# A change to a kernel

A Trainium2 kernel in raw Bass. Each change is traced through the code before it is run; then its result is given, and at the end why.

## The inputs

From the reference program:

~~~python
D_MODEL = 1024
BATCH = 1
SEQ = 1024
DEPTH = 1
DEC_BATCH = 8
DEC_SEQ = 1
PAST_LEN = 2048
PAGE_SIZE = 128
N_HEADS = 16
HEAD_DIM = 64
N_KV_HEADS = 4
GROUP = N_HEADS // N_KV_HEADS
ATTN_WIDTH = N_HEADS * HEAD_DIM
KV_WIDTH = N_KV_HEADS * HEAD_DIM
WINDOW = 128
ATTN_BLOCK = WINDOW
ATTN_SCALE = HEAD_DIM ** -0.5
NEG_BIG = -1e30
SGU_CHUNK = 128
SGU_WIDTH = D_MODEL
SGU_GROUPS = 8
SGU_GROUP_DIM = SGU_WIDTH // SGU_GROUPS
D_FF = 4 * D_MODEL
EPS = 1e-6
IN_SIZES = (SGU_WIDTH, SGU_WIDTH, ATTN_WIDTH, KV_WIDTH, KV_WIDTH, D_MODEL, D_MODEL)
IN_WIDTH = sum(IN_SIZES)
IN_OFFSETS = tuple(int(o) for o in np.cumsum(IN_SIZES)[:-1])
kernel_name = "hybrid_gated_sgu_swa_decoder_step"
_drawn_inputs = setup_inputs
def setup_inputs(seed: int = 0) -> dict:
    key = jax.random.key(seed)
    ks = jax.random.split(key, 20)
    nrm = lambda k, shape, scale: jax.random.normal(k, shape, jnp.float32) * scale
    gain = lambda k, shape: 1.0 + nrm(k, shape, 0.02)
    cache_shape = (DEPTH, DEC_BATCH, WINDOW, N_KV_HEADS, HEAD_DIM)
    return {
        "x_prompt": nrm(ks[0], (BATCH, SEQ, D_MODEL), 1.0),
        "x_sample": nrm(ks[1], (DEC_BATCH, DEC_SEQ, D_MODEL), 1.0),
        "cache_k_win": nrm(ks[2], cache_shape, 1.0),
        "cache_v_win": nrm(ks[3], cache_shape, 1.0),
        "ln1_g": gain(ks[4], (DEPTH, D_MODEL)),
        "w_in": nrm(ks[5], (DEPTH, D_MODEL, IN_WIDTH), D_MODEL ** -0.5),
        "sgu_norm_g": gain(ks[6], (DEPTH, SGU_WIDTH)),
        "sgu_w": nrm(ks[7], (DEPTH, SGU_GROUPS, SGU_CHUNK, SGU_CHUNK), 0.5 * SGU_CHUNK ** -0.5),
        "sgu_b": 1.0 + nrm(ks[8], (DEPTH, SGU_GROUPS, SGU_CHUNK), 0.1),
        "attn_sinks": nrm(ks[9], (DEPTH, N_HEADS), 1.0),
        "w_oa": nrm(ks[10], (DEPTH, SGU_WIDTH, D_MODEL), SGU_WIDTH ** -0.5),
        "w_ob": nrm(ks[11], (DEPTH, ATTN_WIDTH, D_MODEL), ATTN_WIDTH ** -0.5),
        "w_out": nrm(ks[12], (DEPTH, D_MODEL, D_MODEL), D_MODEL ** -0.5),
        "ln2_g": gain(ks[13], (DEPTH, D_MODEL)),
        "w_up": nrm(ks[14], (DEPTH, D_MODEL, D_FF), D_MODEL ** -0.5),
        "w_down": nrm(ks[15], (DEPTH, D_FF, D_MODEL), D_FF ** -0.5),
        "lnf_g": gain(ks[16], (D_MODEL,)),
    }
def setup_inputs(seed=0):
    import zlib
    import numpy as np
    out = dict(_drawn_inputs(seed))
    spreads = {}
    factors = {'ln1_g': 2.717, 'sgu_norm_g': 19.523, 'ln2_g': 3.099, 'lnf_g': 23.461, 'attn_sinks': 5.943}
    for name, (base, spread) in spreads.items():
        noise = np.random.default_rng([zlib.crc32(name.encode()), seed]).standard_normal(out[name].shape)
        drawn = base * np.exp(spread * noise) if base else spread * noise
        out[name] = __import__('jax').numpy.asarray(drawn.astype(out[name].dtype))
    for name, factor in factors.items():
        out[name] = (out[name] * factor).astype(out[name].dtype)
    return out
~~~

## The kernel

This version passes the check below. Parts that the changes do not touch are left out, as marked.

~~~python
from contextlib import ExitStack
import concourse.bass as bass
from concourse import mybir
from concourse.alu_op_type import AluOpType as ALU
F32 = mybir.dt.float32
F32R = mybir.dt.float32r
ACT = mybir.ActivationFunctionType
ds = bass.ds
class Chain:
    def __init__(self, eng, sem):
        self.eng, self.sem, self.n, self.local, self.outer = eng, sem, 0, 0, []
    def link(self, instruction):
# ... lines 13 to 19 left out
        before, per = self.outer.pop()
        assert self.local == per, self.local
        self.n, self.local = before + turns * per, 0
def build_trunk(nc, x_prompt, x_sample, cache_k, cache_v, ln1_g, w_in, sgu_norm_g, sgu_w, sgu_b,
                sinks, w_oa, w_ob, w_out, ln2_g, w_up, w_down, lnf_g,
                y_prompt, y_sample, k_win_p, v_win_p, k_win_s, v_win_s, sgu_v_s, x_keep, xn_keep, h_keep):
    P = 128
    SEQ, D = x_prompt.shape[1], x_prompt.shape[2]
    NB = x_sample.shape[0]
    T = SEQ + NB
    NT = 3
    TN = T // NT
    KT = D // P
    NBLK = SEQ // P
    NTOK = NBLK + 1
    W, NG, HD = cache_k.shape[2], cache_k.shape[3], cache_k.shape[4]
    H = sinks.shape[1]
    HPG = H // NG
# ... lines 38 to 41 left out
    ROWS = [P] * NBLK + [NB]
    assert T == NT * TN and TN <= 512 and W == P and HD == 64 and HPG == 4 and GS == KT and NB * H == P
    OU, OV, OQ = 0, D, 2 * D
    OK = OQ + H * HD
    OVA = OK + NG * HD
    OGA = OVA + NG * HD
    OGB = OGA + D
    w_in, w_oa, w_ob, w_out = w_in[0], w_oa[0], w_ob[0], w_out[0]
# ... lines 50 to 57 left out
    with ExitStack() as ctx:
        at = [(nc.sbuf_base + 31) // 32 * 32]
        def region(nbytes):
            start = at[0]
            at[0] += (nbytes + 31) // 32 * 32
            assert at[0] <= nc.sbuf_usable_end, at[0]
            return start
        def place(name, shape, dt, offset):
            return nc.alloc_sbuf_tensor_at(name, shape, dt, offset=offset)
# ... lines 67 to 71 left out
        ACTB = KT * T * 4
        r_0, r_0b, r_1, r_2, r_3 = (region(ACTB) for _ in range(5))
        xn_hi = place("xn_hi", [P, KT, T], F32R, r_0)
        xn_lo = place("xn_lo", [P, KT, T], F32R, r_0b)
        gate = place("gate", [P, KT, T], F32, r_0)
        xf = place("xf", [P, KT, T], F32, r_0)
        gf_row = place("gf_row", [P, D], F32, r_0)
        x_stage = place("x_stage", [P, NTOK, D], F32, r_1)
        b_all = place("b_all", [P, KT, T], F32, r_1)
        xn = place("xn", [P, KT, T], F32, r_1)
        h_t = place("h_t", [P, KT, T], F32, r_1)
        sq_acc = place("sq_acc", [P, 2, T], F32, r_1 + 4 * KT // 2 * T)
        r_f = place("r_f", [P, KT, T], F32, r_1)
        y_junk = place("y_junk", [P, 2, D // 2], F32, r_1)
        q_st, k_hi, k_lo, v_dup = [], [], [], []
        for par, r_ in enumerate((r_2, r_3)):
            q_st.append(place(f"q_st{par}", [P, HPG, T], F32R, r_))
            k_hi.append(place(f"k_hi{par}", [P, T], F32R, r_ + 4 * HPG * T))
            k_lo.append(place(f"k_lo{par}", [P, T], F32R, r_ + 4 * (HPG + 1) * T))
            v_dup.append(place(f"v_dup{par}", [P, NBLK, HD], F32, r_ + 4 * (HPG + 2) * T))
        o = 4 * (HPG + 2) * T + 8 * NBLK * HD
        assert o + 4 * T <= ACTB
# ... lines 94 to 100 stand in the diff
        x_t = place("x_t", [P, KT, T], F32, r_3)
        y_t = place("y_t", [P, YS, D], F32, r_3)
        CB = NB * NG * HD * 4
        ck = place("ck", [P, NB, NG * HD], F32, r_3)
        cv = place("cv", [P, NB, NG * HD], F32, r_3 + CB)
# ... lines 106 to 108 left out
        prod_t = place("prod_t", [HD, NB, H], F32, o + 512)
        dbias = place("dbias", [P, W + 1], F32, o + 1024)
        dprob = place("dprob", [P, W + 2], F32, o + 1024 + 544)
        dp_t = place("dp_t", [P, NB, H], F32, o + 2624)
        dself = place("dself", [P, P], F32, o + 3136)
        d_o = place("d_o", [HD, NB, H], F32, o + 3648)
        assert o + 4160 <= r_3 + 8 * KT // 2 * T // 2 + 4 * (KT // 2 * P) * 4 + 4 * P
        r_raw, r_whi, r_wlo = (region(2 * KT * P * 4) for _ in range(3))
# ... lines 117 to 122 stand in the diff
        MW = MH * P
        wbuf = [place(f"wbuf{n}", [P, MH, MW], F32, at_) for n, at_ in enumerate(
            (r_3 + 8 * MH * HT + 4 * MH * MW + 4 * NB * HPG, r_3 + 8 * MH * HT, r_0b, r_0b + 4 * MH * MW, r_raw))]
        t_0 = place("t_0", [P, MH, HT], F32, r_0b + 8 * MH * MW)
        t_1 = place("t_1", [P, MH, HT], F32, r_0b + 8 * MH * MW + 4 * MH * HT)
        gv_row = place("gv_row", [P, D], F32, r_0b + 8 * MH * MW)
        bb = place("bb", [P, GS, P], F32, r_0b + 8 * MH * MW + 4 * D)
        vn = place("vn", [P, 2, D], F32, r_0b + 8 * MH * MW + 4 * MH * HT)
        wp_hi = place("wp_hi", [P, 2, MH, 2 * P], F32R, r_whi)
# ... lines 132 to 138 left out
        nsink_g = sb("nsink_g", [P, HPG])
        slope_row, nsink_row = sb("slope_row", [P, 1]), sb("nsink_row", [P, 1])
        nmax, den, rden = (sb(n, [P, 2, HPG]) for n in ("nmax", "den", "rden"))
        dstat = sb("dstat", [P, 4])
        r_dec = region(4 * NB * H + 4 * NG * NB)
        q_dec = place("q_dec", [HD, NB, H], F32, r_dec)
        k_dec, v_dec = place("k_dec", [HD, NG, NB], F32, r_dec + 4 * NB * H), sb("v_dec", [HD, NG, NB])
        wt_dec = place("wt_dec", [NB, GS, NB], F32, r_dec)
        wt00 = place("wt00", [NB, GS], F32, r_dec + 4 * NB * H)
        r_s = region(4 * T + 8 * MH * HT)
        dist8 = place("dist8", [P, 2 * P], F32, r_s)
        abias = place("abias", [P, HPG, 2 * P], F32, r_s + 1024)
        SW = 2 * P + 1
        prob = place("prob", [P, 2, HPG, SW], F32, r_s + 1024 + 8 * HPG * P)
        o = r_s + 1024 + 8 * HPG * P + 8 * HPG * SW
        kv_t = [kv_t0, place("kv_t1", [P, T], F32, o)]
        kv_tail = place("kv_tail", [P, 2, 2 * HD], F32, o + 4 * T)
        assert o + 4 * T + 16 * HD <= at[0]
        wt = place("wt", [P, GS, P], F32, r_s)
        sgu_raw = place("sgu_raw", [P, GS, P], F32, r_s + 4 * T)
        sq_tmp = place("sq_tmp", [P, 2, HT], F32, r_s)
# ... lines 160 to 170 stand in the diff
        def by3(ap):
            return ap.rearrange("p (b t) -> p b t", b=NT)
        def toks(t):
            return slice(t * P, t * P + ROWS[t])
        def sem(name):
            return ctx.enter_context(nc.semaphore(name))
        w_loaded = [sem("w_loaded0"), sem("w_loaded1")]
        w_hi_ready, w_split = sem("w_hi_ready"), sem("w_split")
        job_done = sem("job_done")
        bank_done, bank_hi, bank_free, gate_free = sem("bank_done"), sem("bank_hi"), sem("bank_free"), sem("gate_free")
# ... lines 181 to 184 left out
        sq_done, rstd_done, rstd_spread = sem("sq_done"), sem("rstd_done"), sem("rstd_spread")
        xt_done, xt_moved, xt_moved_v, x_kept = (sem(n) for n in ("xt_done", "xt_moved", "xt_moved_v", "x_kept"))
        xg_done, xn_ready, xhi_done, xn_done = sem("xg_done"), sem("xn_ready"), sem("xhi_done"), sem("xn_done")
# ... lines 188 to 198 left out
        dbias_ready = sem("dbias_ready")
        nsink_ready = sem("nsink_ready")
        sgu_in, sgu_masked, wt_turned, wt_ready = sem("sgu_in"), sem("sgu_masked"), sem("wt_turned"), sem("wt_ready")
# ... lines 202 to 208 stand in the diff
        res_in = {(kh, th): sem(f"res_in{kh}{th}") for kh in range(2) for th in range(2)}
        sq_ready, sq_added = sem("sq_ready"), sem("sq_added")
        ss_ready, var_ready, rs_ready, rb_ready, rb_moved = (sem(n) for n in ("ss_ready", "var_ready", "rs_ready", "rb_ready", "rb_moved"))
# ... lines 212 to 235 left out
        w_of = [(w_ob, 0, 0), (w_in, 0, OV), (w_in, 0, OU), (w_in, 0, OGA), (w_oa, 0, 0), (w_out, 0, 0)]
        for c in range(NC):
            w_of += [(w_up, 0, c * D), (w_down, c * D, 0)]
        def banks_at(u):
            if u < 0:
                return [NT * 3 - 1, NT * 3]
# ... lines 242 to 298 left out
        def finished(g, w):
            return [(g - 1, 7)] * (w == 0 and g > 0) + [(g, m) for m in FIN.get(w, ())]
# ... lines 301 to 305 left out
        def _(sp):
            for t in range(NBLK):
                sp.dma_start(x_stage[:, t, :], x_prompt[0, t * P:(t + 1) * P, :]).then_inc(x_in[t], 16)
            sp.dma_start(x_stage[0:NB, NBLK, :], x_sample[:, 0, :]).then_inc(x_in[NBLK], 16)
            def load(j, s, two):
                sp.wait_ge(w_split, j + 1)
                for dst, src in two:
                    sp.dma_start(dst, src).then_inc(w_loaded[s], 16)
            def load_block(j, s, w, row, col):
                halves = w[ds(row, D), ds(col, P)].rearrange("(two k p) n -> two p k n", two=2, p=P)
                load(j, s, [(raw[:, s, h * KT // 2:(h + 1) * KT // 2, :], halves[h]) for h in (1, 0)])
# ... lines 317 to 339 stand in the diff
                                 src[0, :, 1:W].rearrange("b t g d -> b (t g d)")).then_inc(win_stored, 16)
            with sp.Fori(0, KT // 2) as i:
                for s in range(2):
                    load_block(i * 2 + JB + s, s, w_in, 0, i * 2 * P + s * P + OGB)
            def load_quarter(g, name):
                part = {"s2": "22", "11 again": "21"}.get(name, name)
                mh, kh = int(part[0]) - 1, int(part[1]) - 1
                w, row, col = w_of[g]
                row, col = row + kh * MH * P, col + mh * MW
                sp.dma_start(wbuf[roles(g)[name[:2]]][:, :, :],
                             w[row:row + MW, col:col + MW].rearrange("(k p) n -> p k n", p=P)).then_inc(wb_loads(g, name)[0], 16)
            def bring(g, x, kept, quarter_, landed):
# ... lines 352 to 356 left out
                cols = slice(th * HT, (th + 1) * HT)
                sp.dma_start(x[:, MH * kh:MH * kh + MH, cols],
                             kept[MH * P * kh:MH * P * (kh + 1), cols].rearrange("(k p) t -> p k t", p=P)).then_inc(landed[quarter_], 16)
# ... lines 360 to 363 left out
            sp.wait_ge(w_split, JW + 2)
            load_quarter(0, "s2")
            sp.wait_ge(job_done, JW + 1)
            load_quarter(0, "21")
            load_quarter(0, "22")
            for g in range(NM):
                for w in range(14):
# ... lines 371 to 381 left out
                    if g == G_U and w == 0:
                        sp.wait_ge(vn_ready, NTOK)
                        sp.dma_start(sgu_v_s[0, :, 0, :], vn[0:NB, NBLK % 2, :]).then_inc(vs_stored, 16)
# ... lines 385 to 402 left out
                    if g == G_V and w == 10:
                        sp.wait_ge(xp_split, 2 * (7 * G_V + 6))
                        sp.dma_start(gv_row[:, :], sgu_norm_g.to_broadcast([P, D])).then_inc(gain_in, 16)
                        sp.dma_start(bb[:, :, :].rearrange("p g t -> p (g t)"),
                                     sgu_b.rearrange("a g t -> a (g t)").to_broadcast([P, GS * P])).then_inc(gain_in, 16)
            sp.wait_ge(xp_split, 2 * 7 * (NM - 1))
            sp.dma_start(gf_row[:, :], lnf_g.rearrange("(a n) -> a n", a=1).to_broadcast([P, D])).then_inc(gf_in, 16)
            for t in range(NTOK):
                sp.wait_ge(y_ready, t + 1)
                dst = y_prompt[0, t * P:(t + 1) * P, :] if t < NBLK else y_sample[:, 0, :]
                sp.dma_start(dst, y_t[0:ROWS[t], t % YS, :]).then_inc(y_stored[t % YS], 16)
            for s in range(YS):
                sp.wait_ge(y_stored[s], 16 * ((NTOK + YS - 1 - s) // YS))
            sp.wait_ge(vs_stored, 16)
            sp.wait_ge(win_stored, 32)
            sp.wait_ge(tail_out, 64 * NG)
# ... lines 419 to 427 stand in the diff
            nc.gpsimd.memset(mhalf[:, :], -0.5)
            chain.link(nc.gpsimd.memset(var[:, :], 1.0))
            chain.link(nc.gpsimd.memset(ident[:, :], 0.0))
            nc.gpsimd.affine_select(out=ident[:, :], in_=ident[:, :], compare_op=ALU.not_equal, fill=1.0,
                                    base=0, pattern=[[-1, P]], channel_multiplier=1).then_inc(const_ready, 1)
            for t in range(NTOK):
                r = ROWS[t]
                pool.wait_ge(sq_done, t + 1)
                chain.link(nc.gpsimd.tensor_scalar(var[0:r, t:t + 1], ssq[0:r, t:t + 1], 1.0 / D, EPS,
                                                   ALU.mult, ALU.add))
                nc.gpsimd.tensor_tensor(rstd[0:r, t:t + 1], var[0:r, t:t + 1], mhalf[0:r, 0:1],
                                        ALU.pow).then_inc(rstd_done, 1)
                if t == 0:
# ... lines 441 to 450 stand in the diff
            nc.gpsimd.memset(ones[:, :], 1.0)
            chain.link(nc.gpsimd.iota(dist8[:, :], pattern=[[8, 2 * P]], base=-8 * P, channel_multiplier=-8,
                                      allow_small_or_imprecise_dtypes=True))
# ... lines 454 to 458 left out
            def unit(u, slot, b):
                lo = P if b == 0 else 0
                pool.wait_ge(rden_done, u + 1)
                p = prob[:, slot, :, lo:2 * P]
                nc.gpsimd.tensor_tensor(p, p, rden[:, slot, :].unsqueeze(2).to_broadcast([P, HPG, 2 * P - lo]),
                                        ALU.mult).then_inc(probs_ready, 1)
            pool.wait_ge(nsink_ready, 1)
            def bias(g):
                nc.gpsimd.tensor_copy(nsink_g[:, :], nsink[:, g * HPG:(g + 1) * HPG])
                nc.gpsimd.tensor_tensor(
                    abias[:, :, :], dist8[:, :].unsqueeze(1).to_broadcast([P, HPG, 2 * P]),
                    slopes[:, g * HPG:(g + 1) * HPG].unsqueeze(2).to_broadcast([P, HPG, 2 * P]),
                    ALU.mult).then_inc(abias_ready, 1)
            bias(0)
            for u in range(NU):
                if u % NBLK == NBLK - 1 and u + 1 < NU:
                    pool.wait_ge(scores_masked, HPG * (u + 1))
# ... lines 476 to 553 left out
            for t in range(NTOK):
                r = ROWS[t]
                pool.wait_ge(y_sq, t + 1)
                chain.link(nc.gpsimd.tensor_scalar(var[0:r, t:t + 1], ssq[0:r, t:t + 1], 1.0, EPS, ALU.mult, ALU.add))
# ... lines 558 to 560 left out
        def _(act):
            def copy(dst, src):
                return nc.scalar.activation(dst, src, ACT.Copy)
            def copy_scaled(dst, src, scale):
                return nc.scalar.activation(dst, src, ACT.Copy, scale=scale)
            with nc.allow_non_contiguous_dma(reason="gains to partitions, 4 KB"):
                act.dma_start(g1[:, :], ln1_g[0].rearrange("(k p) -> p k", p=P)).then_inc(g1_in, 16)
# ... lines 568 to 581 stand in the diff
                if t >= 1:
                    act.wait_ge(sq_done, t)
                nc.scalar.activation(tmp[0:r, :], x_stage[0:r, t, :], ACT.Square,
                                     accum_out=ssq[0:r, t:t + 1]).then_inc(sq_done, 1)
                act.wait_ge(xt_done, t + 1)
                copy(x_t[:, 0:KA, toks(t)], turned(t)[:, 0:KA, 0:r]).then_inc(xt_moved, 1)
# ... lines 588 to 594 stand in the diff
            act.dma_start(x_keep.rearrange("(k p) t -> p k t", p=P), x_t[:, :, :]).then_inc(x_kept, 16)
# ... lines 596 to 610 stand in the diff
                last.then_inc(bank_hi, 1)
            def exps(u):
                slot, lo = u % 2, P if u % NBLK == 0 else 0
                for h in range(HPG):
                    act.wait_ge(scores_masked, HPG * u + h + 1)
                    s_ = prob[:, slot, h, lo:SW]
                    last = nc.scalar.activation(s_, s_, ACT.Exp, scale=-1.0, bias=nmax[:, slot, h:h + 1],
                                                accum_out=den[:, slot, h:h + 1])
                last.then_inc(exp_done, 1)
            def move_pt(u):
                act.wait_ge(probs_turned, u + 1)
                if u >= 1:
                    act.wait_ge(pv_done, u)
                copy(p_t[:, 1, :, :], ps[:, 4 + 2 * (u % 2), :].rearrange("p (h q) -> p h q", h=HPG)).then_inc(pt_a, 1)
            def out(u):
                g, b = u // NBLK, u % NBLK
# ... lines 627 to 637 stand in the diff
            act.wait_ge(x_kept, 16)
            exps(0)
            for u in range(NU):
                g, b = u // NBLK, u % NBLK
# ... lines 642 to 649 left out
                if b in (0, 2, 5):
                    w_high(j + {0: 1, 2: 2, 5: 3}[b])
                if b == 3:
                    act.wait_ge(tail_ready, g * 2 + 2)
                    for kv, (wp, ws) in enumerate(((k_win_p, k_win_s), (v_win_p, v_win_s))):
                        act.dma_start(ws[0, :, W - 1].rearrange("b g d -> b (g d)")[:, g * HD:(g + 1) * HD],
                                      kv_tail[0:NB, 1, kv * HD:(kv + 1) * HD]).then_inc(tail_out, 16)
# ... lines 657 to 662 left out
            for dst, src in ((ck, cache_k), (cv, cache_v)):
                act.dma_start(dst[:, :, :], src[0].rearrange("b w g d -> w b (g d)")).then_inc(cache_in, 16)
            act.dma_start(sgu_raw[:, :, :], sgu_w[0].rearrange("g t s -> t g s")).then_inc(sgu_in, 16)
            w_high(JB + 4)
            bank_high(NS)
            bank_high(NS + 1)
            for b in range(NB):
# ... lines 670 to 672 left out
                copy(ck_t[:, b % 2, :, :], ps[0:HD, 6 + b % 2, :].rearrange("p (g w) -> p g w", g=NG)).then_inc(dk_moved, 1)
# ... lines 674 to 687 left out
            def w_high_piece(h):
                g, i, q = h // 14, h // 2 % 7, h % 2
                act.wait_ge(*((job_done, JW + h) if h < 2 else (prod_done, 2 * (h - 1))))
# ... lines 691 to 696 left out
                copy(wp_hi[:, h % 2], w_source(g, i, q)).then_inc(wp_hi_ready, 1)
            def x_high(n, half):
# ... lines 699 to 715 left out
                else:
                    again = 9 if g not in in_place else 1
                    pairs = g == G_OUT and i == 2
                    act.wait_ge(t_added, t_count(g, 2 + 2 * half if pairs else {2: 3, 3: 5, 4: 7, 5: again}[i] + half))
                copy(xp_hi[n % 2][:, 2 * half:2 * half + 2, :], x_source(g, i, half)).then_inc(xp_hi_ready, 1)
# ... lines 721 to 760 left out
            with nc.allow_non_contiguous_dma(reason="one number of each group"):
                act.dma_start(wt00[:, :], sgu_w[0, :, 0, 0:1].rearrange("g s -> s g").to_broadcast([NB, GS])).then_inc(gain_in, 16)
# ... lines 763 to 768 left out
            for h in range(HALVES):
# ... lines 770 to 788 left out
                if g == G_V and w == 13:
                    for t in range(NTOK):
                        r, bank = ROWS[t], 2 * (t % 2)
# ... lines 792 to 796 left out
                        nc.scalar.activation(vn[0:r, t % 2, :].rearrange("p (a b) -> p a b", a=2), ps[0:r, bank:bank + 2, :],
                                             ACT.Square, accum_out=ssq[0:r, t:t + 1]).then_inc(v_sq, 1)
                for m in {(G_OUT, 11): (0, 1), (G_OUT, 12): (2, 3), (G_OUT, 13): (4, 5), (G_UP, 0): (6,), (G_UP, 1): (7,)}.get((g, w), ()):
                    square(m)
            for t in range(NTOK):
                r, bank = ROWS[t], 2 * (t % 4)
# ... lines 803 to 805 left out
                nc.scalar.activation(y_junk[0:r, :, :], ps[0:r, bank:bank + 2, :], ACT.Square, scale=float(D) ** -0.5,
                                     accum_out=ssq[0:r, t:t + 1]).then_inc(y_sq, 1)
        @block.vector
        def _(dve):
            chain = Chain(dve, chain_v)
            tt, ts, cp = nc.vector.tensor_tensor, nc.vector.tensor_scalar, nc.vector.tensor_copy
            def split_lo(j, s):
                dve.wait_ge(w_hi_ready, j + 1)
                tt(w_lo[:, s], raw[:, s], w_hi[:, s].bitcast(F32), ALU.subtract).then_inc(w_split, 1)
            def copy_xt(t):
                dve.wait_ge(xt_done, t + 1)
                cp(x_t[:, KA:KT, toks(t)], turned(t)[:, KA:KT, 0:ROWS[t]]).then_inc(xt_moved_v, 1)
# ... lines 818 to 828 stand in the diff
                    scale_x(t - 1)
# ... lines 830 to 836 stand in the diff
            def bank_low(n):
                j, b = n // NT, n % NT
                cols = slice(b * TN, (b + 1) * TN)
                dve.wait_ge(bank_hi, n + 1)
                if j >= JB:
                    dve.sem_inc(bank_free, 1)
# ... lines 843 to 861 stand in the diff
                if u >= 2:
                    dve.wait_ge(probs_turned, u - 1)
                if u % NBLK == 0:
                    dve.wait_ge(abias_ready, u // NBLK + 1)
                cp(prob[:, slot, :, 2 * P], nsink_g[:, :])
                for h in range(HPG):
                    c = (h % 2) * 2 * P
                    nc.vector.tensor_tensor_reduce(
                        out=prob[:, slot, h, lo:2 * P], in0=ps[:, 3 + 2 * slot + h // 2, c + lo:c + 2 * P],
                        in1=abias[:, h, lo:2 * P], scale=-SCALE, scalar=nsink_g[:, h:h + 1],
                        op0=ALU.add, op1=ALU.min, accum_out=nmax[:, slot, h:h + 1]).then_inc(scores_masked, 1)
# ... lines 873 to 875 left out
            def move_pt(u):
# ... lines 877 to 879 left out
                if u % NBLK == 0:
                    dve.sem_inc(pt_v, 1)
                else:
                    cp(p_t[:, 0, :, :], ps[:, 3 + 2 * (u % 2), :].rearrange("p (h q) -> p h q", h=HPG)).then_inc(pt_v, 1)
            def move_v(g, n):
                dve.wait_ge(kv_turned, 3 * g + n + 1)
                if n == 1:
                    if g >= 1:
                        dve.wait_ge(tail_out, 64 * g)
# ... lines 889 to 901 stand in the diff
            for u in range(NU):
                g, b = u // NBLK, u % NBLK
                j = (g + 1) * 3
                if b < 2:
                    move_v(g, b)
                if b == 2:
                    dve.wait_ge(kv_turned, 3 * g + 3)
                    cp(kv_tail[0:NB, 1, :], ps[0:NB, 7, 0:P]).then_inc(tail_ready, 1)
                if u + 1 < NU:
                    mask(u + 1)
                for n in banks_at(u - 1):
                    if n >= 3 * NT:
# ... lines 914 to 917 left out
                if b in (0, 2, 5):
                    w = j + {0: 1, 2: 2, 5: 3}[b]
                    split_lo(w, w % 2)
            for n in banks_at(NU - 1):
                bank_low(n)
            split_lo(JB + 4, 0)
            dve.wait_ge(pv_done, NU)
            for col, row in ((slopes, slope_row), (nsink, nsink_row)):
                chain.link(tt(dself[:, :].rearrange("p (b h) -> p b h", b=NB), ident[:, :].rearrange("p (b h) -> p b h", b=NB),
                              col[:, :].unsqueeze(1).to_broadcast([P, NB, H]), ALU.mult))
                chain.link(nc.vector.reduce_sum(row[:, :], dself[:, :], axis=mybir.AxisListType.X))
            dve.wait_ge(dbias_ready, 1)
            ts(dbias[:, :], dbias[:, :], slope_row[:, 0:1], None, ALU.mult)
            cp(dprob[:, W + 1:W + 2], nsink_row[:, :])
            tt(prod_t[:, :, :].rearrange("p b (g h) -> p b g h", g=NG), q_dec[:, :, :].rearrange("p b (g h) -> p b g h", g=NG),
               k_dec[:, :, :].rearrange("p g b -> p b g").unsqueeze(3).to_broadcast([HD, NB, NG, HPG]),
               ALU.mult).then_inc(dprod_ready, 1)
            split_lo(JB + 5, 1)
            dve.wait_ge(dst_done, NB)
            cp(st_sb[:, :], ps[:, 5, 0:P]).then_inc(dst_moved, 1)
# ... lines 938 to 945 left out
            ts(dself[:, :], ident[:, :], dprob[:, W:W + 1], None, ALU.mult).then_inc(dprobs, 1)
            split_lo(JB + 7, 1)
            dve.wait_ge(dp_turned, 1)
            cp(dp_t[:, :, :].rearrange("p b h -> p (b h)"), ps[:, 3, 0:P]).then_inc(dp_moved, 1)
# ... lines 950 to 961 left out
            def w_low_piece(h):
                g, i, q = h // 14, h // 2 % 7, h % 2
                dve.wait_ge(wp_hi_ready, h + 1)
                tt(wp_lo[:, h % 2], w_source(g, i, q), wp_hi[:, h % 2].bitcast(F32), ALU.subtract).then_inc(wp_split, 1)
            def x_low(n, half):
                two = slice(2 * half, 2 * half + 2)
                dve.wait_ge(xp_hi_ready, 2 * n + half + 1)
                tt(xp_lo[n % 2][:, two, :], x_source(n // 7, n % 7, half), xp_hi[n % 2][:, two, :].bitcast(F32),
                   ALU.subtract).then_inc(xp_split, 1)
            def out_dve(h):
# ... lines 972 to 974 left out
                for p in (2 * (h % 2), 2 * (h % 2) + 1):
# ... lines 976 to 978 left out
                    slot = out_slot(c_of[g], i, p)
# ... lines 980 to 982 left out
                    tt(slot, slot, banks(p), ALU.subtract if minus else ALU.add).then_inc(out_v, 1)
            def finish_up(g, m):
# ... lines 985 to 987 left out
                nc.vector.scalar_tensor_tensor(
                    out=c, in0=c, scalar=0.0, in1=rstd_b[:, th * HT:(th + 1) * HT].unsqueeze(1).to_broadcast([P, 2, HT]),
                    op0=ALU.max, op1=ALU.mult).then_inc(fin_v, 1)
            def finish_a(m):
                dve.wait_ge(*act_done(G_U, m))
                a_ = c_half(mix, m)
                tt(a_, a_, c_half(gate, m), ALU.mult).then_inc(fin_v, 1)
            def finish_ob(m):
# ... lines 996 to 999 left out
                tt(c, c, c_half(gate_b, m), ALU.mult).then_inc(fin_v, 1)
            def finish_oa(m):
# ... lines 1002 to 1004 left out
                tt(c, c, c_half(gate, m), ALU.mult).then_inc(fin_v, 1)
            def blocks(g, n):
                return [[quarter(x_of[g], kh, th, n) for th in range(2)] for kh in range(2)]
            def x_sum1(g, n):
                b = blocks(g, n)
                if g == G_OB:
                    dve.wait_ge(job_done, JW + 1)
# ... lines 1012 to 1020 left out
                tt(x_source(g, 5, n), b[0][0], b[0][1], ALU.subtract).then_inc(t_added, 1)
            def x_sum2(g, n):
# ... lines 1023 to 1029 left out
                nc.vector.scalar_tensor_tensor(out=x_source(g, 2, n), in0=b[1][1], scalar=-1.0, in1=x_source(g, 5, n),
                                               op0=ALU.mult, op1=ALU.subtract).then_inc(t_added, 1)
            def x_sum3(g, n):
                b = blocks(g, n)
                tt(x_source(g, 3, n), b[1][1], b[0][1], ALU.subtract).then_inc(t_added, 1)
            def x_sum4(g, n):
                b = blocks(g, n)
                nc.vector.scalar_tensor_tensor(out=x_source(g, 4, n), in0=x_source(g, 2, n), scalar=-1.0, in1=b[1][0],
                                               op0=ALU.mult, op1=ALU.subtract).then_inc(t_added, 1)
# ... lines 1039 to 1068 left out
            cp(wt[:, :, :], ps[:, 6:8, :].rearrange("p a (g q) -> p (a g) q", q=P)).then_inc(wt_ready, 1)
            w_low_piece(0)
            def scale_v(t):
                r, bank = ROWS[t], 2 * (t % 2)
                dve.wait_ge(v_rstd, t + 1)
                dve.wait_ge(v_sq, t + 1)
                nc.vector.scalar_tensor_tensor(
                    out=vn[0:r, t % 2, :].rearrange("p (a b) -> p a b", a=2), in0=ps[0:r, bank:bank + 2, :],
                    scalar=rstd[0:r, t:t + 1], in1=gv_row[0:r, :].rearrange("p (a b) -> p a b", a=2),
                    op0=ALU.mult, op1=ALU.mult).then_inc(vn_ready, 1)
            def move_mixed(t):
                r, bank = ROWS[t], 4 + 2 * (t % 2)
# ... lines 1081 to 1084 left out
            for h in range(HALVES):
# ... lines 1086 to 1090 left out
                if (g, w) == (G_UP, 3):
                    for n, (bank, t0, t1) in enumerate(RB):
                        dve.wait_ge(rb_ready, n + 1)
                        w_ = min(t1 * P, T) - t0 * P
                        cp(rstd_b[:, t0 * P:t0 * P + w_], ps[:, bank, 0:w_]).then_inc(rb_moved, 1)
# ... lines 1096 to 1130 left out
            for t in range(NTOK):
                r, bank = ROWS[t], 2 * (t % 4)
# ... lines 1133 to 1135 left out
                nc.vector.scalar_tensor_tensor(
                    out=y_t[0:r, t % YS, :].rearrange("p (a b) -> p a b", a=2), in0=ps[0:r, bank:bank + 2, :],
                    scalar=rstd[0:r, t:t + 1], in1=gf_row[0:r, :].rearrange("p (a b) -> p a b", a=2),
                    op0=ALU.mult, op1=ALU.mult).then_inc(y_ready, 1)
        @block.tensor
        def _(pe):
            mm = nc.tensor.matmul
            def turn(out, in_, r=P):
                return nc.tensor.transpose(out, in_, ident[0:r, 0:r])
            def bank(j, n, s, b, ready=None, ks=range(KT)):
                if b == 0:
                    pe.wait_ge(w_split, j + 3)
                if ready is not None:
                    pe.wait_ge(xn_done, ready)
                if n is not None:
                    pe.wait_ge(bank_free, n + 1)
                for k in ks:
                    for p, (w, x) in enumerate(((w_hi, xn_hi), (w_hi, xn_lo), (w_lo, xn_hi))):
                        last = mm(ps[:, b, 0:TN], w[:, s, k, :], x[:, k, b * TN:(b + 1) * TN],
                                  start=(k == 0 and p == 0), stop=(k == KT - 1 and p == 2))
                if k == KT - 1:
                    last.then_inc(bank_done if b < NT - 1 else job_done, 1)
            def spread_rstd(place_, t):
                r = ROWS[t]
                return mm(place_, rstd[0:r, t:t + 1].to_broadcast([r, P]), ident[0:r, 0:r], start=True, stop=True)
            pe.wait_ge(const_ready, 1)
            def spread(t):
                pe.wait_ge(rstd_done, t + 1)
# ... lines 1164 to 1169 stand in the diff
                if t >= 2:
                    pe.wait_ge(xt_moved, t - 1)
                    pe.wait_ge(xt_moved_v, t - 1)
                for k in range(KT):
                    last = turn(turned(t)[:, k, 0:r], x_stage[0:r, t, k * P:(k + 1) * P], r)
# ... lines 1175 to 1186 stand in the diff
                lo, slot = P if b == 0 else 0, b % 2
                if b in (0, 2, 5):
                    pe.wait_ge(bank_free, n0 + NT + 6 + ((b + 1) * P - 1) // TN + 1)
                pe.wait_ge(pt_a, u + 1)
                pe.wait_ge(pt_v, u + 1)
                keys = slice((b - 1) * P + lo, (b + 1) * P)
                for h in range(HPG):
                    c = (h % 2) * 2 * P
                    for n, k_ in enumerate((k_hi[par], k_lo[par])):
                        last = mm(ps[:, 3 + 2 * slot + h // 2, c + lo:c + 2 * P], q_st[par][:, h, b * P:(b + 1) * P],
                                  k_[:, keys], start=(n == 0), stop=(n == 1))
                last.then_inc(scores_ready, 1)
            def turn_probs(u, b):
                pe.wait_ge(probs_ready, u + 1)
                for kb in range(1 if b == 0 else 0, 2):
                    for h in range(HPG):
                        last = turn(ps[:, 3 + 2 * (b % 2) + kb, h * P:(h + 1) * P], prob[:, b % 2, h, kb * P:(kb + 1) * P])
                last.then_inc(probs_turned, 1)
            def values(u, par, b):
# ... lines 1206 to 1209 left out
                for kb in range(first, 2):
                    for odd in range(2):
                        last = mm(ps[odd * HD:(odd + 1) * HD, 7, 0:2 * P], v_dup[par][:, b - 1 + kb, :],
                                  p_t[:, kb, :, :].rearrange("p (t r) q -> p r t q", r=2)[:, odd],
                                  start=(kb == first), stop=(kb == 1))
                last.then_inc(pv_done, 1)
# ... lines 1216 to 1222 stand in the diff
                filler(n)
            for u in range(NU):
                g, b = u // NBLK, u % NBLK
                par = g % 2
                if b < 3:
                    pe.wait_ge(o_moved, u)
                    if b < 2:
                        for t in range(4):
                            last = turn(ps[:, 7, t * P:(t + 1) * P], kv_t[par][:, (4 * b + t) * P:(4 * b + t + 1) * P])
                    else:
                        last = turn(ps[0:NB, 7, 0:P], kv_t[par][:, SEQ:T])
                    last.then_inc(kv_turned, 1)
                if u + 1 < NU:
                    scores(u + 1, 3 * NT * ((u + 1) // NBLK), (u + 1) // NBLK % 2, (u + 1) % NBLK)
# ... lines 1237 to 1246 left out
            def gate_bank(m):
                if m < NT:
                    pe.wait_ge(bank_free, NS + m + 1)
                else:
                    pe.wait_ge(gate_free, m - NT + 1)
                n = NS + m
                bank(n // NT, None, n // NT % 2, n % NT)
# ... lines 1254 to 1283 left out
            mm(ps[0:HD, 7, 0:P], ones[:, 0:HD], dself[:, :], start=True, stop=True).then_inc(dp_turned, 1)
# ... lines 1285 to 1309 left out
            def turn_v(t):
                r, bank = ROWS[t], 2 * (t % 2)
# ... lines 1312 to 1316 left out
            def mix_v(t):
                r, bank = ROWS[t], 4 + 2 * (t % 2)
# ... lines 1319 to 1346 left out
            def turn_y(t):
                r, bank = ROWS[t], 2 * (t % 4)
# ... lines 1349 to 1408 left out
~~~

## The check

Each version is built for the chip and then run in the instruction-level simulator with its race detector on. The run must end, and the outputs must be finite and agree with the reference within bounds. A version can fail by a data race, a semaphore race, a deadlock, NaN or inf, wrong values, a read of memory that it has not written, or a refusal by the build. The simulator fills memory that was never written with NaN and refuses most reads of bytes that still belong to an earlier tile.

## Change 1, to the kernel above

~~~diff
--- before.py
+++ after.py
@@ -94,7 +94,6 @@
         kv_t0 = place("kv_t0", [P, T], F32, r_2 + o)
         p_t = place("p_t", [P, 2, HPG, P], F32, r_3 + o)
         YS = 4
-        xg = place("xg", [P, 3, KT, P], F32, r_2 + 4 * D)
         gate_b = place("gate_b", [P, KT, T], F32, r_2)
         mix = place("mix", [P, KT, T], F32, r_2)
         res = place("res", [P, KT, T], F32, r_2)
@@ -117,6 +116,7 @@
         raw = place("raw", [P, 2, KT, P], F32, r_raw)
         w_hi = place("w_hi", [P, 2, KT, P], F32R, r_whi)
         w_lo = place("w_lo", [P, 2, KT, P], F32R, r_wlo)
+        kv_raw = place("kv_raw", [P, KT, P], F32, r_whi)
         HT = T // 2
         HN = HT // 2
         MH = KT // 2
@@ -160,11 +160,17 @@
         rstd_b = place("rstd_b", [P, T], F32, r_s)
         xp_hi = [place(f"xp_hi{n}", [P, MH, HT], F32R, at_) for n, at_ in enumerate((r_3, r_s + 4 * T))]
         xp_lo = [place(f"xp_lo{n}", [P, MH, HT], F32R, at_ + 4 * MH * HT) for n, at_ in enumerate((r_3, r_s + 4 * T))]
-        tmp = place("tmp", [P, D], F32, r_s + 4 * T)
+        tmp = place("tmp", [P, D], F32, o)
+        XS, XB = 5, 4 * KT * P
+        assert 4 * D + 3 * XB <= 4 * HPG * T and 2 * XB <= 8 * HPG * SW
+        xg = [place(f"xg{n}", [P, KT, P], F32, at_) for n, at_ in enumerate(
+            [r_2 + 4 * D + XB * n for n in range(3)] + [r_s + 1024 + 8 * HPG * P + XB * n for n in range(2)])]
         ps = ctx.enter_context(nc.psum_tensor("ps", [P, 8, 512], F32))
         def pset(s, rows=slice(0, P)):
             return ps[rows, 3 * s:3 * s + 3, 0:TN]
         KA = KT // 2
+        def kv_part(n):
+            return ps[:, 6 + n, P:4 * P] if n < 2 else ps[:, 5, 0:2 * P + NB]
         def turned(t):
             first = 2 + 2 * (t % 2)
             return ps[:, first:first + 2, :].rearrange("p a (k q) -> p (a k) q", q=P)
@@ -202,7 +208,8 @@
         gain_in = sem("gain_in")
         gate_ready, vt_turned, v_sq, v_rstd, vn_ready, mixed, mix_ready = (sem(n) for n in ("gate_ready", "vt_turned", "v_sq", "v_rstd", "vn_ready", "mixed", "mix_ready"))
         vs_stored = sem("vs_stored")
-        xn_kept = [sem(f"xn_kept{n}") for n in range(3)]
+        xn_kept = [sem(f"xn_kept{n}") for n in range(XS)]
+        kv_in, kv_done = sem("kv_in"), sem("kv_done")
         xn_in = {(kh, th): sem(f"xn_in{kh}{th}") for kh in range(2) for th in range(2)}
         h_added = [sem(f"h_added{m}") for m in range(8)]
         h_kept = [sem(f"h_kept{n}") for n in range(4)]
@@ -317,23 +324,24 @@
             def keep_xn(t):
                 sp.wait_ge(xn_ready, t + 1)
                 sp.dma_start(xn_keep[:, toks(t)].rearrange("(k p) t -> p k t", p=P),
-                             xg[:, t % 3, :, 0:ROWS[t]]).then_inc(xn_kept[t % 3], 16)
+                             xg[t % XS][:, :, 0:ROWS[t]]).then_inc(xn_kept[t % XS], 16)
             for g in range(NG):
                 j, s = 3 * g, g % 2
-                load(j, s, [(raw[:, s, :, half * HD:(half + 1) * HD],
-                             w_in[:, g * HD + col:(g + 1) * HD + col].rearrange("(k p) n -> p k n", p=P))
-                            for half, col in ((0, OK), (1, OVA))])
+                halves = [(half * HD, w_in[:, g * HD + col:(g + 1) * HD + col].rearrange("(k p) n -> p k n", p=P))
+                          for half, col in ((0, OK), (1, OVA))]
                 if g == 0:
-                    for t in range(3):
-                        keep_xn(t)
+                    for col, src in halves:
+                        sp.dma_start(kv_raw[:, :, col:col + HD], src).then_inc(kv_in, 16)
+                else:
+                    load(j, s, [(raw[:, s, :, col:col + HD], src) for col, src in halves])
                 load_block(j + 1, 1 - s, w_in, 0, g * 2 * P + OQ)
+                load_block(j + 2, s, w_in, 0, g * 2 * P + P + OQ)
                 if g == 0:
                     with nc.allow_non_contiguous_dma(reason="gains to partitions, 4 KB"):
                         sp.dma_start(g2[:, :], ln2_g[0].rearrange("(k p) -> p k", p=P)).then_inc(small_in, 16)
                     sp.dma_start(nsink[:, :], sinks.to_broadcast([P, H])).then_inc(small_in, 16)
-                    for t in range(3, NTOK):
+                    for t in range(NTOK):
                         keep_xn(t)
-                load_block(j + 2, s, w_in, 0, g * 2 * P + P + OQ)
                 if g in (1, 2):
                     dst, src = ((k_win_s, cache_k), (v_win_s, cache_v))[g - 1]
                     sp.dma_start(dst[0, :, 0:W - 1].rearrange("b t g d -> b (t g d)"),
@@ -419,9 +427,11 @@
         @block.gpsimd
         def _(pool):
             chain = Chain(pool, chain_p)
-            pool.sem_inc(w_split, 2)
-            pool.sem_inc(job_done, 1)
-            pool.sem_inc(bank_free, NT)
+            pool.sem_inc(w_split, 3)
+            pool.sem_inc(w_hi_ready, 1)
+            pool.sem_inc(job_done, 2)
+            pool.sem_inc(bank_done, 2)
+            pool.sem_inc(bank_free, 2 * NT)
             pool.sem_inc(pt_a, 2)
             pool.sem_inc(pt_v, 2)
             pool.sem_inc(o_moved, 1)
@@ -441,10 +451,11 @@
                     pool.wait_ge(g1_in, 16)
                 pool.wait_ge(xt_moved, t + 1)
                 pool.wait_ge(xt_moved_v, t + 1)
-                if t >= 3:
-                    pool.wait_ge(xn_done, t - 2)
-                    pool.wait_ge(xn_kept[t % 3], 16 * (t // 3))
-                nc.gpsimd.tensor_tensor(xg[:, t % 3, :, 0:r], x_t[:, :, toks(t)],
+                if t >= XS:
+                    pool.wait_ge(xn_done, t - XS + 1)
+                    pool.wait_ge(kv_done, t - XS + 1)
+                    pool.wait_ge(xn_kept[t % XS], 16 * (t // XS))
+                nc.gpsimd.tensor_tensor(xg[t % XS][:, :, 0:r], x_t[:, :, toks(t)],
                                         g1[:, :].unsqueeze(2).to_broadcast([P, KT, r]), ALU.mult).then_inc(xg_done, 1)
             for h in range(H):
                 nc.gpsimd.memset(slopes[:, h:h + 1], 2.0 ** (-8.0 * (h + 1) / H))
@@ -568,14 +579,16 @@
             act.wait_ge(const_ready, 1)
             nc.scalar.activation(dstat[:, 3:4], mhalf[:, 0:1], ACT.Square)
             def w_high(j):
-                act.wait_ge(w_loaded[j % 2], j // 2 * 32 + 32)
-                if j >= 2:
+                act.wait_ge(w_loaded[j % 2], j // 2 * 32 + j % 2 * 32)
+                if j == 2:
+                    act.wait_ge(kv_done, NTOK)
+                elif j > 2:
                     act.wait_ge(job_done, j)
                 copy(w_hi[:, j % 2], raw[:, j % 2]).then_inc(w_hi_ready, 1)
             def high(t):
                 r = ROWS[t]
                 act.wait_ge(xn_ready, t + 1)
-                copy(xn_hi[:, :, toks(t)], xg[:, t % 3, :, 0:r]).then_inc(xhi_done, 1)
+                copy(xn_hi[:, :, toks(t)], xg[t % XS][:, :, 0:r]).then_inc(xhi_done, 1)
             for t in range(NTOK):
                 r = ROWS[t]
                 act.wait_ge(x_in[t], 16)
@@ -588,7 +601,7 @@
                 if t >= 2:
                     high(t - 2)
                 if t == 4:
-                    w_high(0)
+                    w_high(1)
             high(NTOK - 2)
             high(NTOK - 1)
             act.wait_ge(xt_moved_v, NTOK)
@@ -596,15 +609,20 @@
             def bank_high(n):
                 j, b = n // NT, n % NT
                 cols = slice(b * TN, (b + 1) * TN)
-                act.wait_ge(*((bank_done, 2 * j + b + 1) if b < 2 else (job_done, j + 2)))
+                src = ps[:, b, 0:TN]
+                if j == 0:
+                    cols, src = slice(3 * b * P, min(3 * (b + 1) * P, T)), kv_part(b)
+                    act.wait_ge(kv_done, 3 * (n + 1))
+                else:
+                    act.wait_ge(*((bank_done, 2 * j + b + 1) if b < 2 else (job_done, j + 2)))
                 if j >= JB:
                     copy(gate_b[:, j - JB, cols], ps[:, b, 0:TN]).then_inc(bank_hi if n < NS else gate_free, 1)
                     return
                 par, pair = j // 3 % 2, j % 3 - 1
                 if pair < 0:
-                    copy(kv_t[par][:, cols], ps[:, b, 0:TN])
+                    copy(kv_t[par][:, cols], src)
                     for half in range(2):
-                        last = copy(k_hi[par][half * HD:(half + 1) * HD, cols], ps[0:HD, b, 0:TN])
+                        last = copy(k_hi[par][half * HD:(half + 1) * HD, cols], src[0:HD, :])
                 else:
                     for half in range(2):
                         last = copy(q_st[par][0:HD, 2 * pair + half, cols], ps[half * HD:(half + 1) * HD, b, 0:TN])
@@ -627,11 +645,10 @@
                 act.wait_ge(pv_done, u + 1)
                 copy(b_all[:, 2 * g:2 * g + 2, b * P:(b + 1) * P],
                      ps[:, 7, 0:2 * P].rearrange("p (t q) -> p t q", t=2)).then_inc(o_moved, 1)
-            w_high(1)
             for n in range(3 * NT - 1):
                 if n == NT:
                     for slot in range(3):
-                        act.wait_ge(xn_kept[slot], 3 * 16)
+                        act.wait_ge(xn_kept[slot], 2 * 16)
                 bank_high(n)
                 if n in (2, 5):
                     w_high(n // NT + 2)
@@ -818,11 +835,11 @@
             def scale_x(t):
                 dve.wait_ge(xg_done, t + 1)
                 dve.wait_ge(rstd_spread, t + 1)
-                x_ = xg[:, t % 3, :, 0:ROWS[t]]
+                x_ = xg[t % XS][:, :, 0:ROWS[t]]
                 tt(x_, x_, ps[:, 6 + t % 2, 0:ROWS[t]].unsqueeze(1).to_broadcast([P, KT, ROWS[t]]), ALU.mult).then_inc(xn_ready, 1)
             def low(t):
                 dve.wait_ge(xhi_done, t + 1)
-                tt(xn_lo[:, :, toks(t)], xg[:, t % 3, :, 0:ROWS[t]], xn_hi[:, :, toks(t)].bitcast(F32), ALU.subtract).then_inc(xn_done, 1)
+                tt(xn_lo[:, :, toks(t)], xg[t % XS][:, :, 0:ROWS[t]], xn_hi[:, :, toks(t)].bitcast(F32), ALU.subtract).then_inc(xn_done, 1)
             for t in range(NTOK):
                 copy_xt(t)
                 if t >= 1:
@@ -830,7 +847,7 @@
                 if t >= 2:
                     low(t - 2)
                 if t == 4:
-                    split_lo(0, 0)
+                    split_lo(1, 1)
             scale_x(NTOK - 1)
             low(NTOK - 2)
             low(NTOK - 1)
@@ -843,19 +860,23 @@
                     return
                 par, g, pair = j // 3 % 2, j // 3, j % 3 - 1
                 dec = slice(TN - NB, TN)
+                src = ps[:, b, 0:TN]
+                if j == 0:
+                    cols, src, dec = slice(3 * b * P, min(3 * (b + 1) * P, T)), kv_part(b), slice(2 * P, 2 * P + NB)
                 for half in range(2):
                     rows = slice(half * HD, (half + 1) * HD)
                     if pair < 0:
-                        last = tt(k_lo[par][rows, cols], ps[0:HD, b, 0:TN], k_hi[par][rows, cols].bitcast(F32), ALU.subtract)
+                        last = tt(k_lo[par][rows, cols], src[0:HD, :], k_hi[par][rows, cols].bitcast(F32), ALU.subtract)
                     else:
                         h = 2 * pair + half
                         last = tt(q_st[par][HD:P, h, cols], ps[rows, b, 0:TN], q_st[par][0:HD, h, cols].bitcast(F32), ALU.subtract)
                         if b == NT - 1:
                             last = cp(q_dec[:, :, g * HPG + h], ps[rows, b, dec])
                 if pair < 0 and b == NT - 1:
-                    cp(k_dec[:, g, :], ps[0:HD, b, dec])
-                    last = cp(v_dec[:, g, :], ps[HD:P, b, dec])
-                last.then_inc(bank_free, 1)
+                    cp(k_dec[:, g, :], src[0:HD, dec])
+                    last = cp(v_dec[:, g, :], src[HD:P, dec])
+                if j > 0:
+                    last.then_inc(bank_free, 1)
             def mask(u):
                 slot, lo = u % 2, P if u % NBLK == 0 else 0
                 dve.wait_ge(scores_ready, u + 1)
@@ -889,13 +910,14 @@
                     cp(kv_tail[:, 0, :], ps[:, 7, 3 * P:4 * P]).then_inc(tail_ready, 1)
                 cp(v_dup[g % 2][:, 4 * n:4 * n + 4, :],
                    ps[:, 7, :].rearrange("p (t c) -> p t c", t=4)[:, :, HD:P]).then_inc(v_moved, 1)
-            split_lo(1, 1)
             dve.wait_ge(small_in, 32)
             ts(nsink[:, :], nsink[:, :], -1.0, None, ALU.mult).then_inc(nsink_ready, 1)
             for n in range(3 * NT - 1):
                 bank_low(n)
                 if n in (2, 5):
                     split_lo(n // NT + 2, n // NT % 2)
+            dve.wait_ge(xn_kept[3], 2 * 16)
+            dve.wait_ge(xn_kept[4], 16)
             mask(0)
             bank_low(3 * NT - 1)
             recip(0)
@@ -1164,6 +1186,18 @@
                 if t >= 2:
                     pe.wait_ge(xn_ready, t - 1)
                 spread_rstd(ps[:, 6 + t % 2, 0:ROWS[t]], t).then_inc(rstd_spread, 1)
+            def keys_values(t):
+                r = ROWS[t]
+                if t == 0:
+                    pe.wait_ge(kv_in, 32)
+                if t == 6:
+                    pe.wait_ge(xt_moved, 8)
+                    pe.wait_ge(xt_moved_v, 8)
+                pe.wait_ge(xn_ready, t + 1)
+                for k in range(KT):
+                    last = mm(kv_part(t // 3)[:, t % 3 * P:t % 3 * P + r], kv_raw[:, k, :], xg[t % XS][:, k, 0:r],
+                              start=(k == 0), stop=(k == KT - 1))
+                last.then_inc(kv_done, 1)
             for t in range(NTOK):
                 r = ROWS[t]
                 pe.wait_ge(x_in[t], 16)
@@ -1175,12 +1209,18 @@
                 last.then_inc(xt_done, 1)
                 if t >= 2:
                     spread(t - 2)
+                for e in {5: (0,), 6: (1, 2), 7: (3,), 8: (4,)}.get(t, ()):
+                    keys_values(e)
                 if t >= 7:
-                    bank(0, 0, 0, 0, ready=3, ks=range((t - 7) * KT // 2, (t - 6) * KT // 2))
+                    bank(1, 3, 1, 0, ready=3, ks=range((t - 7) * KT // 2, (t - 6) * KT // 2))
             spread(NTOK - 2)
-            bank(0, 1, 0, 1, ready=6, ks=range(KT // 2))
+            keys_values(5)
+            bank(1, 4, 1, 1, ready=6, ks=range(KT // 2))
             spread(NTOK - 1)
-            bank(0, 1, 0, 1, ks=range(KT // 2, KT))
+            keys_values(6)
+            bank(1, 4, 1, 1, ks=range(KT // 2, KT))
+            keys_values(7)
+            keys_values(8)
             pe.wait_ge(xt_moved, NTOK)
             pe.wait_ge(xt_moved_v, NTOK)
             def scores(u, n0, par, b):
@@ -1216,7 +1256,7 @@
             def filler(n):
                 first = n < 3 * NT
                 bank(n // NT, n, n // NT % 2, n % NT, ready=min(NTOK, -(-(n % NT + 1) * TN // P)) if first else None)
-            for n in range(2, 3 * NT - 1):
+            for n in range(NT + 2, 3 * NT - 1):
                 filler(n)
             scores(0, 0, 0, 0)
             for n in banks_at(-1):
~~~

### Trace

1. Hunks in order.
 - `xg` leaves its one [P,3,KT,P] place and becomes five tiles: three at `r_2 + 4*D`, two inside `prob`. `tmp` moves to `o`.
 - `kv_raw` is placed at `r_whi`.
 - `kv_part(n)` names PSUM banks 6 and 7 columns 128:512, and bank 5 columns 0:264.
 - Semaphores: `xn_kept` grows to five; `kv_in` and `kv_done` are new.
 - SP: job 0 loads `kv_raw`; `keep_xn` and the job 2 load change order.
 - Pool: initial increments change; the reuse waits on `xg` use `XS`.
 - ACT: `w_high` and `bank_high`, and the `xn_kept` waits, change.
 - DVE: `split_lo(1, 1)` moves up, `bank_low` gains a job 0 case, and two waits come before `mask(0)`.
 - PE: `keys_values` is new; job 0's `bank` calls become job 1's; the filler starts at 5.

2. Space and aliases. XB = 4*8*128 = 4096. 4*D + 3*XB = 16384 against 4*4*1032 = 16512, and 2*XB = 8192 against 8*4*257 = 8224, so both asserts hold. `tmp` takes 4096 bytes at `o`, inside `kv_t1`'s 4128; ACT writes both, and `kv_t1` only from job 3. `kv_raw` occupies 4096 bytes, exactly `w_hi[:, 0]`.

3. Is `w_hi[:, 0]` overwritten while `kv_raw` is in use? `w_high(1)` writes slot 1 only. `w_high(2)` has `act.wait_ge(kv_done, NTOK)`, and the ninth increment follows the last matmul that reads `kv_raw`. PE's first read waits for `kv_in` at 32, both DMAs in full. Closed.

4. Weight counters. `w_loaded[1]` gets 32 from job 1 and `w_loaded[0]` gets 32 from job 2; the new expression gives 32 for j=1, 32 for j=2, 64 for j=3. `w_split` starts at 3: the loads of jobs 1 and 2 ask for 2 and 3. Job 3 asks for 4, which is `split_lo(1, 1)`. That split asks `w_hi_ready` for 2: Pool's 1 plus `w_high(1)`. PE's job 1 asks `w_split` for 4. These agree.

5. Bank counters. `bank_free` starts at 6 and job 0 no longer adds, so after `bank_low(n)` it is n+4, the old number. Bank n=5 asks for 6 and proceeds; its bank 2 is protected by the `xt_moved` and `xt_moved_v` waits at NTOK. `bank_done` starts at 2: n=3 asks for 3 and n=4 for 4. Job 1's last bank asks `job_done` for 3, which is 2 plus one. Could Pool's increments mix with PE's? PE and ACT first wait for `const_ready`, which Pool raises later. Closed.

6. Deadlock over five `xg` slots? Pool t=5 needs `kv_done` 1, `xn_done` 1 and `xn_kept[0]` 16. `keys_values(0)` is issued at PE t=5 and needs only `xn_ready` 1. Pool t=6 needs kv 1 and t=7 needs kv 2, both at PE t=6, requiring `xn_ready` 3. Pool t=8 needs kv 3 at PE t=7, requiring 4. Spread 7 needs `rstd_done` 8, and spread 8 needs `rstd_done` 9; both can be reached. `keys_values(8)` needs `xn_ready` 9, after spread 8. No cycle appears.

7. Reuse of `xg` places. Slots hold tiles 0,5; 1,6; 2,7; 3,8; 4. ACT waits 32 for slots 0 to 2 before job 1 writes `q_st`, and `kv_done` 9 has passed. Can DVE's `low` still read there? For n=3 and n=4, h=1 bytes start at 4128, over xg0, last tile 5; PE had passed `xn_done` 6 before kv 8. At n=5 the wait on `job_done` follows `xn_done` 9. DVE waits 32 and 16 for slots 3 and 4 before `mask(0)` writes `prob`. Closed.

8. Values. Bank 5's part is 264 columns, tokens 768 to 1031; `dec` = 256:264 gives tokens 1024 to 1031. Stationary columns are K then V, so rows 0:64 are K and 64:128 V, as the consumers expect. Bank 5 also serves `turned(7)`; `if t == 6` waits for 8 on both moves, and `turned(8)` uses banks 2 and 3. `spread` with `start=True` in bank 6 clears bits, not data, and each `keys_values` group is issued whole, so no partial sum is lost.

9. Does PE write bank 6 or 7 while another engine reads it? `spread_rstd(ps[:, 6 + t % 2, 0:ROWS[t]], t)` uses columns 0:128 of banks 6 and 7, and DVE's `scale_x(t)` reads them: `ps[:, 6 + t % 2, 0:ROWS[t]]`. `keys_values` writes columns 128:512 of the same banks, on all four quadrants.
 - PE t=6: `spread(4)` writes bank 6 and raises `rstd_spread` to 5. Next, `keys_values(1)` and (2) write bank 6, waiting only for `xn_ready` 2 and 3.
 - `scale_x(4)` reads bank 6 and would raise `xn_ready` to 5. Nothing makes kv 1 or 2 wait for 5.
 - PE t=7: `spread(5)` writes bank 7, then `keys_values(3)` writes bank 7 after `xn_ready` 4; `scale_x(5)` raises 6. Unordered again.
 - PE t=8: `spread(6)` in bank 6, then `keys_values(4)` in bank 7, waiting for `xn_ready` 5 while `scale_x(5)` would give 6. Unordered too.

10. Do disjoint columns save it? The Trainium skill's PSUM page says a TensorE write and a VectorE read in one bank and quadrant collide even at disjoint columns, without arbitration, and that guarding must be by bank and quadrant. The old `spread` kept this: `pe.wait_ge(xn_ready, t - 1)` finishes the earlier reader of its bank. The new matmuls have no counterpart. At t=6 kv 1 usually finds its input ready, so it runs just as `scale_x(4)` is released by `rstd_spread`.

11. Later reads of these banks: ACT's `bank_high(0)` comes after `high(8)`, hence after `xn_ready` 9 and all spreads; `bank_low` follows `bank_hi`. These are ordered.

12. Forecast: counters, aliases and values agree. The remaining fault is the unordered PE write against the DVE read in banks 6 and 7, first possible at kv 0 against `scale_x(2)` and likely at kv 1 against `scale_x(4)`. It counts as a PSUM bank conflict. The doubt is whether the check tracks banks or only bytes; by bytes alone the version would pass.

Verdict before the run: it fails with a data race (chance of passing: 36 in 100).

### Result

The version failed with a data race.

~~~text
PsumBankConflict: PSUM bank conflict (core 0): PE WRITE(ps) and the earlier DVE READ(ps) both use PSUM bank 6, partitions 0-31, and nothing orders them: the earlier instruction is DVE instruction #8 and engine PE is only synchronized with DVE instructions through #7.
Prior Instruction I-3495 : DVE TensorTensor wait:S[rstd_spread]>=3 out=[dt.float32@xg2_140_set:[[1024, 128], [1, 1024]]] in=[dt.float32@xg2_140_set:[[1024, 128], [1, 1024]], dt.float32@ps_set+3072:[[4096, 128], [0, 8], [1, 128]]] op=AluOpType.mult  update:S[xn_ready]++1
Current Instruction I-6128 :  PE Matmult wait:S[xn_ready]>=1 out=[dt.float32@ps_set+3200:[[4096, 128], [1, 128]]] in=[dt.float32@xg0_138_set:[[1024, 128], [1, 128]], dt.float32@kv_raw_89_set:[[1024, 128], [1, 128]]] start_tensor_calc=True stop_tensor_calc=False tile_size=(128, 128) tile_position=(0, 0) 
~~~

## Trying a fix

Steps 9 and 12 found it. The PE write at ps+3200 after `xn_ready` 1 is `keys_values(0)` in bank 6; DVE instruction #8, reading ps+3072 after `rstd_spread` 3, is `scale_x(2)`. Each bank 6 or 7 group needs its bank's latest `scale_x` finished.

~~~diff
--- before.py
+++ after.py
@@ -1194,5 +1194,5 @@
                     pe.wait_ge(xt_moved, 8)
                     pe.wait_ge(xt_moved_v, 8)
-                pe.wait_ge(xn_ready, t + 1)
+                pe.wait_ge(xn_ready, {0: 3, 1: 5, 2: 5, 3: 6, 4: 6, 5: 8}.get(t, t + 1))
                 for k in range(KT):
                     last = mm(kv_part(t // 3)[:, t % 3 * P:t % 3 * P + r], kv_raw[:, k, :], xg[t % XS][:, k, 0:r],
~~~

The latest spreads before groups 0 to 5 in their banks are 2, 4, 4, 5, 5 and 7, so counts 3, 5, 5, 6, 6 and 8 finish those reads. The new risk is deadlock: `scale_x(5)` needs only `kv_done` 1 and `scale_x(7)` only 3, both raised earlier, so none appears. Groups 6 to 8 use bank 5, guarded by the move waits. What remains is a hidden second fault in left-out lines or in the reuse of space. Chance of passing: 85 in 100.

The patched version passed the check.

The pass confirms that the six counts order the matmuls of banks 6 and 7 behind the DVE reads without a deadlock; the patched version was not run on a chip. It cures the fault and keeps every part of the change. In exchange PE cannot start group 1 until `scale_x(4)` is done, and its later transposes come behind that wait.

## Why change 1 failed

The rule comes from the Trainium skill's PSUM page: two engines must not use one bank and quadrant at once.

In the original kernel only `spread` wrote banks 6 and 7 during this loop, and its own wait finished the bank's earlier reader.

A chip would be harmed whenever the accesses overlap: the page says nothing arbitrates, the run ends with 1004, and colliding reads mostly return wrong data. No chip run shows it here.

The trace in hindsight. Steps 9 and 10 decided it. Step 6 is inexact where it says that `keys_values(0)` "needs only `xn_ready` 1": it also waits for `kv_in` 32, as step 3 says, which depends on no `xg` slot.

Step 9 walked t=6, 7 and 8 and skipped t=5; step 12 supplied the pair that the run reported. Step 9 also left out what follows the loop: `keys_values(5)` writes bank 7 after `spread(7)` but waits only for `xn_ready` 6, while `scale_x(7)`, which reads bank 7, gives 8. The first run stopped before the later pairs, and the patched version orders them too.

The failing run settles the doubt in step 12: the checker tracks banks, since the columns 0:128 and 128:256 are disjoint. "usually finds its input ready" in step 10 was a guess about timing that the finding did not need.

To carry over. When new matmuls are put into spare columns of a PSUM bank, list every other engine's access to any columns of that bank in the quadrants the matmuls write, and find the wait that orders each one, since a wait for the matmul's own input may stop short of the latest reader.
